# A change to a kernel

A Trainium2 kernel in raw Bass. Each change is traced through the code before it is run; then its result is given, and at the end why.

## The inputs

From the reference program:

~~~python
D_MODEL = 1024
BATCH = 1
SEQ = 256
DEPTH = 2
NORM_EPS = 1e-6
D_FF = 2816
FFN_RES_SCALE = 0.5
A_HEADS = 8
A_HEAD_DIM = 64
A_PATTERNS = ((128, 1), (512, 4), (2048, 16))
A_BLOCK = 128
B_HEADS = 4
B_HEAD_DIM = 128
B_CONV = 4
B_CHUNK = 64
C_D_INNER = 2 * D_MODEL
C_HEAD_DIM = 64
C_HEADS = C_D_INNER // C_HEAD_DIM
C_GROUPS = 4
C_STATE = 128
C_CONV = 4
C_CHUNK = 64
A_WIDTH = A_HEADS * A_HEAD_DIM
B_WIDTH = B_HEADS * B_HEAD_DIM
EVEN_IN = 3 * A_WIDTH + 4 * B_WIDTH + 2 * B_HEADS
C_XBC = C_D_INNER + 2 * C_GROUPS * C_STATE
ODD_IN = C_D_INNER + C_XBC + C_HEADS
N_EVEN = (DEPTH + 1) // 2
N_ODD = DEPTH // 2
CTX_LEN = 256
GRID_W = 64
N_MIXERS = 3
DA_HEADS = 8
DA_HEAD_DIM = 64
DA_V_DIM = 2 * DA_HEAD_DIM
ROPE_F = DA_HEAD_DIM // 4
ROPE_THETA = 10000.0
Q_BLOCK = 128
FN_GROUPS = 8
FN_GROUP_DIM = D_MODEL // FN_GROUPS
HY_ORDER = 2
HY_EMB = 33
HY_BANDS = (HY_EMB - 1) // 2
HY_FILTER_HIDDEN = 64
HY_SIN_FREQ = 1.0
HY_FAST_DECAY = 0.3
HY_SLOW_DECAY = 1.5
TOP_K = 2
def setup_inputs(seed=0):
    out = dict(first_inputs(seed))
    for name, value in second_inputs(seed + 1).items():
        if name != "x":
            out[name + "_2"] = value
    return out
def setup_inputs(seed=0):
    import zlib
    import numpy as np
    out = dict(_drawn_inputs(seed))
    spreads = {}
    factors = {'odd_conv_b': 3.726,
     'ada_b_2': 2.765,
     'norm1_g_2': 8.0,
     'norm2_g_2': 7.253,
     'attn_lq1_2': 64.0,
     'attn_lk1_2': 64.0,
     'attn_lq2_2': 5.387,
     'attn_lk2_2': 4.903,
     'attn_subln_g_2': 8.0,
     'fnet_b_o_2': 59.048,
     'final_g_2': 8.131}
    for name, (base, spread) in spreads.items():
        noise = np.random.default_rng([zlib.crc32(name.encode()), seed]).standard_normal(out[name].shape)
        drawn = base * np.exp(spread * noise) if base else spread * noise
        out[name] = jnp.asarray(drawn.astype(out[name].dtype))
    for name, factor in factors.items():
        out[name] = (out[name] * factor).astype(out[name].dtype)
    return out
~~~

## The kernel

This version passes the check below. Parts that the changes do not touch are left out, as marked.

~~~python
from contextlib import ExitStack
import concourse.bass as bass
from concourse import mybir
F32 = mybir.dt.float32
F32R = mybir.dt.float32r
I32 = mybir.dt.int32
U32 = mybir.dt.uint32
ALU = mybir.AluOpType
ACT = mybir.ActivationFunctionType
AX_X = mybir.AxisListType.X
P = 128
TOKENS = 256
TB = TOKENS // P
DM = 1024
DC = DM // P
BANK = 512
# ... lines 17 to 21 left out
GRAN = SLOT // 2
SPLITS = 4
# ... lines 24 to 37 left out
N_EXPERTS = 8
MOE_SLOTS = 3 * DM * FF2 // (P * SLOT)
MAX_EXTRA = 3
# ... lines 41 to 63 left out
class Count:
# ... lines 65 to 68 left out
    def __call__(self, sem, k=1):
        self.at[sem.name] = self.at.get(sem.name, 0) + k
        return self.last(sem)
# ... lines 72 to 75 left out
    def last(self, sem, back=0):
        v = self.at.get(sem.name, 0) - back
        return v if self.block is None else v + self.block * self.per[sem.name]
# ... lines 79 to 95 left out
    for tb in range(TB):
# ... lines 97 to 103 left out
    for tb in range(TB):
# ... lines 105 to 112 left out
    for tb in range(TB):
# ... lines 114 to 119 left out
def build_block_kernel(nc, t, const, out):
    ctx = ExitStack()
    with ctx:
# ... lines 123 to 127 left out
        w_hi = sb("w_hi", [P, SPLITS, GRAN], F32R)
        w_lo = sb("w_lo", [P, SPLITS, GRAN], F32R)
        act_hi = sb("act_hi", [P, 16, TOKENS], F32R)
        act_lo = sb("act_lo", [P, 16, TOKENS], F32R)
        h = sb("h", [P, TB, DM])
        xn = sb("xn", [P, TB, DM])
        xt = sb("xt", [P, 2 * DM])
        sg = sb("sg", [P, 2 * BANK])
        hp = sb("hp", [P, 2 * BANK])
        wbc = sb("wbc", [P, DM])
# ... lines 138 to 146 left out
        rt = sb("rt", [P, 16])
        rstd = sb("rstd", [P, 16])
        modt = sb("modt", [P, 64])
        eid = sb("eid", [1, 13], I32)
        ssq = sb("ssq", [P, 16])
# ... lines 152 to 159 left out
        ps = ctx.enter_context(nc.psum_tensor("ps", [P, 8, BANK], F32))
# ... lines 161 to 166 left out
        def banks(b, k=1):
            return ps[:, b:b + k, :].rearrange("p b n -> p (b n)")
# ... lines 169 to 173 left out
        gran_used = sem("gran_used")
        dve_link = sem("dve_link")
# ... lines 176 to 191 left out
        br_done = sem("br_done")
        bt_done = sem("bt_done")
        hh_done = sem("hh_done")
        ht_done = sem("ht_done")
        nhi_done = sem("nhi_done")
# ... lines 197 to 199 left out
        act_sum = sem("act_sum")
# ... lines 201 to 318 left out
        def plan_up(w, n0, width, split=True):
# ... lines 320 to 482 left out
        def _(sp):
# ... lines 484 to 488 left out
            def load(s):
                src, chunks, width, _ = slots[s]
# ... lines 491 to 495 left out
            for s in range(n_slots):
                if s in row_loads:
# ... lines 498 to 500 left out
                    sp.dma_start(wbc[:], row.partition_broadcast(P)).then_inc(wbc_in, 16)
# ... lines 502 to 527 left out
            for tb in range(TB):
                sp.wait_ge(fin, n(fin))
                sp.dma_start(out[0, tb * P:(tb + 1) * P, :], xn[:, tb, :]).then_inc(out_done, 16)
            sp.wait_ge(out_done, n(out_done, 32))
        @block.gpsimd
        def _(pool):
            n = Count()
            def modulation(l):
# ... lines 536 to 541 left out
                for j in range(24):
                    n(ada_sum, 4 if l == 0 and j < 8 else 2)
                    if j + 2 < 24:
                        pool.wait_ge(ada_sum, n.last(ada_sum))
                        load(j + 2)
            def link(ins):
                ins.then_inc(rope_link, 1)
                pool.wait_ge(rope_link, n(rope_link))
# ... lines 550 to 596 left out
            link(pool.tensor_scalar(rstd[:, 4:6], ssq[:, 4:6], 1.0 / DM, EPS, ALU.mult, ALU.add))
            pool.tensor_tensor(rstd[:, 4:6], rstd[:, 4:6], w8(47, 1).to_broadcast([P, TB]), ALU.pow).then_inc(da_rstd, 1)
# ... lines 599 to 604 left out
            for i, (x, at) in enumerate(((da_k, 2), (xn, 0))):
# ... lines 606 to 609 left out
            for u in range(TB * DA_HEADS):
                pool.wait_ge(da_oc, u + 1)
                link(pool.tensor_tensor(rstd[:, u:u + 1], ssq[:, u:u + 1], rt[:, u:u + 1], ALU.add))
                pool.tensor_tensor(rstd[:, u:u + 1], rstd[:, u:u + 1], w8(47, 1), ALU.pow).then_inc(da_rstd, 1)
# ... lines 614 to 616 left out
            for k in range(2):
                c = slice(4 * k, 4 * k + 4)
# ... lines 619 to 646 left out
            for k in range(2):
                for tb in range(TB):
                    at = pos_i[:, 2 * k + tb:2 * k + tb + 1]
                    pool.indirect_dma_start(out=every_in, out_offset=bass.IndirectOffsetOnAxis(ap=at, axis=0),
                                            in_=xn[:, tb, :], in_offset=None).then_inc(rows_moved, 16)
# ... lines 652 to 660 left out
            last = pool.value_load(eid[0:1, 12:13], min_val=N_EXPERTS - 1, max_val=N_EXPERTS + MAX_EXTRA - 1)
            pool.wait_ge(rows_back, last * 16)
# ... lines 663 to 687 left out
        def granule(s, j):
            _, chunks, width, _ = slots[s]
            return chunks // 2, width, j * (chunks // 2) * width
        def nw(l, j):
            return colv[:, V_NW + 48 * l + 8 * j:V_NW + 48 * l + 8 * j + 8]
        def grans(width):
            return 4 if width == BANK else 2
        @block.scalar
        def _(act):
            n = Count()
            gp = [0]
            ahead = [0]
            def hi(k):
                for g in range(gp[0] + ahead[0], gp[0] + k):
                    s = g // 2
                    if g % 2 == 0:
                        act.wait_ge(w_landed[s % RING], n.ring(16 * (s // RING + 1)))
                    c, width, o = granule(s, g % 2)
                    if g >= SPLITS:
                        act.wait_ge(gran_used, n.gran(g - SPLITS + 1))
                    act.activation(w_hi[:, g % SPLITS, 0:c * width], w_raw[:, s % RING, o:o + c * width],
                                   ACT.Copy).then_inc(hi_done, 1)
                gp[0] += k
                ahead[0] = 0
            def hi_ahead(k):
                hi(k)
                gp[0] -= k
                ahead[0] = k
            def sqrt_stats(k):
                act.wait_ge(ms_done, n(ms_done))
                act.activation(rt[:, 0:k], ms[:, 0:k], ACT.Sqrt).then_inc(rt_done, 1)
            def sum_squares(src, waits=None):
                for tb in range(TB):
                    if waits:
                        act.wait_ge(*waits[tb])
                    act.activation(xn[:, tb, :], src(tb), ACT.Square, accum_out=ssq[:, tb:tb + 1]).then_inc(sq_done, 1)
                sqrt_stats(TB)
            def split_banks(rounds=1, scale=None):
                for r in range(rounds):
                    for b in range(4):
                        act.wait_ge(tp_done, n(tp_done))
                        c = 8 * r + 2 * b
                        if scale is None:
                            act.activation(act_hi[:, c:c + 2, :], ps[:, 4 + b, :].rearrange("p (c n) -> p c n", c=2),
                                           ACT.Copy).then_inc(ahi_done, 1)
                            continue
                        for i in range(2):
                            ins = act.activation(act_hi[:, c + i, :], ps[:, 4 + b, i * TOKENS:(i + 1) * TOKENS], ACT.Copy,
                                                 scale=scale(c + i))
                        ins.then_inc(ahi_done, 1)
            def h_split(tb, half, col, bank):
                act.wait_ge(ht_done, n(ht_done))
                for i in range(4):
                    c = 4 * half + i
                    ins = act.activation(act_hi[:, c, tb * P:(tb + 1) * P], ps[:, bank + i // 2, (i % 2) * P:(i % 2 + 1) * P], ACT.Copy,
                                         scale=col[:, c:c + 1])
                    if i % 2:
                        ins.then_inc(nhi_done, 1)
            def post_sums(tb):
                if tb == 0:
# ... lines 748 to 754 stand in the diff
                for tb in range(TB):
                    if after_post:
                        act.wait_ge(hh_done, n(hh_done, 2))
                    ins = act.activation(xn[:, tb, :], h[:, tb, :], ACT.Square, accum_out=ssq[:, 2 + tb:3 + tb])
                ins.then_inc(act_sum, 1)
                act.wait_ge(act_sum, n(act_sum))
                act.activation(rt[:, 2:4], ssq[:, 2:4], ACT.Sqrt, bias=epsc[:, 0:1], scale=1.0 / DM).then_inc(bt_done, 1)
            tail_end = [0]
            def boundary(col, late):
                tail_end[0] = gp[0]
                act.activation(epsc[:, 1:2], epsc[:, 0:1], ACT.Sqrt)
                post_sums(0)
                hi(2)
                h_split(0, 0, col, 6)
                post_sums(1)
                h_split(0, 1, col, late)
                hi(2)
                h_split(1, 0, col, 6)
                h_split(1, 1, col, 2)
                pre_sums()
                act.activation(epsc[:, 1:2], epsc[:, 0:1], ACT.Silu)
            def start(col, late=0):
                act.wait_ge(boot, BOOT)
                act.wait_ge(rows_c, 1)
                hi(2)
                h_split(0, 0, col, 6)
                h_split(0, 1, col, late)
                hi(2)
                h_split(1, 0, col, 6)
                h_split(1, 1, col, 2)
                pre_sums(after_post=False)
                act.activation(epsc[:, 1:2], epsc[:, 0:1], ACT.Silu)
            def y_high(tb, base, bank, scale, shift):
                t = slice(tb * P, (tb + 1) * P)
                act.wait_ge(tp_done, n.last(tp_done) + 1)
                for c in range(4):
                    ins = act.activation(lat_y[:, c, t], ps[:, bank, c * P:(c + 1) * P], ACT.Identity,
                                         scale=modv[:, scale + c:scale + c + 1], bias=modv[:, shift + c:shift + c + 1])
                ins.then_inc(act_link, 1)
                act.wait_ge(act_link, n(act_link))
                act.activation(act_hi[:, base:base + 4, t], lat_y[:, 0:4, t], ACT.Copy).then_inc(ahi_done, 1)
                act.wait_ge(xt_done, n(xt_done))
                act.activation(act_hi[:, base + 4:base + 8, t], lat_y[:, 4:8, t], ACT.Copy).then_inc(ahi_done, 1)
                n(tp_done, 2)
            def to_attention():
                tail_end[0] = gp[0]
# ... lines 801 to 821 left out
            def context(i):
                if i == 1:
                    act.wait_ge(ctx_in, 16)
                    for tb in range(TB):
                        act.activation(xn[:, tb, :], ctx_x[:, tb, :], ACT.Square, accum_out=ssq[:, 4 + tb:5 + tb]).then_inc(sq_done, 1)
                if i == len(steps(FF1)):
                    act.wait_ge(mod_red, CTX_EVICTED)
                    for b in range(4):
                        act.activation(act_hi[:, 2 * b:2 * b + 2, :], ctx_y[:, 2 * b:2 * b + 2, :], ACT.Copy).then_inc(ahi_done, 1)
            def gated(ff, tbs=TB, beside=None, scaled=False, led=False):
                s = steps(ff)
                def hidden(i):
                    c = s[i][1] // P
                    act.wait_ge(hid_t, n(hid_t))
                    src = banks(6, tbs)[:, 0:c * tbs * P].rearrange("p (c n) -> p c n", c=c)
                    base = 8 + 4 * (i % 2)
                    act.activation(act_hi[:, base:base + c, 0:tbs * P], src, ACT.Copy).then_inc(hhi_done, 1)
                for i, (_, width) in enumerate(s):
                    per = grans(width)
# ... lines 841 to 847 left out
                    act.wait_ge(gran_used, n.gran(gp[0] - per))
# ... lines 849 to 852 left out
                    if scaled:
                        for tb in range(tbs):
                            ins = act.activation(sg[:, tb * BANK:tb * BANK + width], ps[:, 4 + tb, 0:width], ACT.Silu,
                                                 scale=rn[:, tb:tb + 1])
                        ins.then_inc(silu_done, 1)
                    else:
                        act.activation(sg[:, 0:tbs * BANK].rearrange("p (b n) -> p b n", b=tbs)[:, :, 0:width],
                                       ps[:, 4:4 + tbs, 0:width], ACT.Silu).then_inc(silu_done, 1)
# ... lines 861 to 867 left out
            def even():
                base = gp[0] - 4
                ends = [4, 8, 12, 14, 18, 22, 26, 30]
                def out(k):
                    j = EV_ORDER[k]
                    act.wait_ge(gran_used, base + ends[k])
# ... lines 874 to 900 left out
                def exps(i):
                    act.wait_ge(at_mx, n(at_mx))
                    for tb, k in ((0, slice(0, P)), (1, slice(P, 3 * P))):
                        ins = act.activation(a_s[:, i % 2, k], a_s[:, i % 2, k], ACT.Exp,
                                             bias=w8(30 + i % 2, 2)[:, tb:tb + 1], accum_out=w8(32 + i % 2, 2)[:, tb:tb + 1])
# ... lines 906 to 922 left out
                def head_squares(bank, at_col, trash):
                    for i in range(B_HEADS):
                        ins = act.activation(trash[:, i, :], ps[:, bank, i * P:(i + 1) * P], ACT.Square,
                                             accum_out=ssq[:, at_col + i:at_col + i + 1])
# ... lines 927 to 960 left out
                act.activation(rt[:, 0:16], ssq[:, 0:16], ACT.Sqrt, bias=epsc[:, 0:1]).then_inc(ev_rt, 1)
# ... lines 962 to 1008 left out
            def odd():
                base = gp[0] - 4
                ends = [4, 8, 10, 14, 18, 22, 26, 30, 34, 38, 42]
                def out(k):
                    j = OD_ORDER[k]
                    act.wait_ge(gran_used, base + ends[k])
# ... lines 1015 to 1057 left out
                def squares(g, T):
                    act.wait_ge(og_yz, 2 * g + T + 1)
                    act.activation(o_xdt[:, T, :], o_z[:, T, g * BANK:(g + 1) * BANK], ACT.Square,
                                   accum_out=ssq[:, 2 * g + T:2 * g + T + 1]).then_inc(act_link, 1)
                    n(act_link)
                def root(k, count):
                    act.wait_ge(act_link, n.last(act_link))
                    act.activation(rt[:, k:k + count], ssq[:, k:k + count], ACT.Sqrt, bias=epsc[:, 0:1],
                                   scale=C_GROUPS / C_INNER).then_inc(og_rt, 1)
                def normed(g, T):
                    act.wait_ge(og_r, min(g, 3) + 1 + (T if g == 3 else 0))
                    y = o_z[:, T, g * BANK:(g + 1) * BANK]
                    act.activation(y, y, ACT.Copy, scale=rstd[:, 2 * g + T:2 * g + T + 1]).then_inc(og_n, 1)
# ... lines 1071 to 1175 left out
            def diff_attention():
                base = gp[0] - 4
                def out(j, dst, bank, tbs, scale=1.0):
                    act.wait_ge(gran_used, base + 4 * (j + 1))
                    act.activation(dst, ps[:, bank:bank + tbs, :], ACT.Copy, scale=scale).then_inc(proj_out, 1)
                def q_copies(i):
                    for b in (2 * i, 2 * i + 1):
                        act.wait_ge(da_turned, TURNED_K + b + 1)
                        act.activation((hp if i else sg)[:, (b % 2) * BANK:(b % 2 + 1) * BANK], ps[:, b, :], ACT.Copy).then_inc(da_qc, 1)
# ... lines 1185 to 1201 left out
                def exps(u):
# ... lines 1203 to 1205 left out
                    for k in range(2):
                        ins = act.activation(xt[:, 1024 * (u % 2) + 512 * k:1024 * (u % 2) + 512 * k + 512],
                                             ps[:, 2 * (u % 2) + k, :], ACT.Exp,
                                             bias=w8(40)[:, 2 * (u % 2) + k:2 * (u % 2) + k + 1],
                                             accum_out=ms[:, 2 * u + k:2 * u + k + 1])
# ... lines 1211 to 1216 left out
                def square(u):
                    act.wait_ge(da_o, u + 1)
                    act.activation(da_sq[:, u, :], ps[:, 6 + u % 2, 0:P], ACT.Square, accum_out=ssq[:, u:u + 1]).then_inc(da_oc, 1)
                def o_high(head):
                    act.wait_ge(da_turned, TURNED_Q + head + 1)
                    act.activation(act_hi[:, head, :], ps[:, 5, 0:TOKENS], ACT.Copy, scale=w8(45, 1)).then_inc(ahi_done, 1)
# ... lines 1223 to 1236 left out
            def half_root(tb, sem, count=1):
                act.wait_ge(sem, n(sem, count))
                act.activation(xn[:, tb, :], h[:, tb, :], ACT.Square, accum_out=ssq[:, tb:tb + 1]).then_inc(act_sum, 1)
                act.wait_ge(act_sum, n(act_sum))
                act.activation(rt[:, tb:tb + 1], ssq[:, tb:tb + 1], ACT.Sqrt, bias=epsc[:, 0:1], scale=1.0 / DM).then_inc(bt_done, 1)
            def fourier():
# ... lines 1243 to 1252 left out
                for b in range(4):
                    act.wait_ge(ft_x, n(ft_x))
                    act.activation(act_hi[:, 2 * b:2 * b + 2, :], ps[:, b, :].rearrange("p (c n) -> p c n", c=2), ACT.Copy).then_inc(ft_c, 1)
                hi(4)
            def experts():
                def gathered():
                    for k in range(2):
                        act.wait_ge(mo_xc, n(mo_xc))
                        act.activation(act_hi[:, 4 * k:4 * k + 4, 0:P], mo_xe[k].rearrange("p (c n) -> p c n", c=4),
# ... lines 1262 to 1265 left out
                act.activation(xt[:, 0:DM], banks(0, 2), ACT.Copy).then_inc(ro_act, 1)
                half_root(1, h_ready)
                act.activation(epsc[:, 1:2], epsc[:, 0:1], ACT.Exp)
                for tb in range(TB):
                    act.wait_ge(ro_dve, 4 if tb else 1)
                    act.activation(xn[:, tb, :], h[:, tb, :], ACT.Copy, scale=rstd[:, tb:tb + 1]).then_inc(ro_act, 1)
# ... lines 1272 to 1274 left out
                act.activation(wbc[:], banks(2, 2), ACT.Copy).then_inc(ro_act, 1)
# ... lines 1276 to 1278 left out
                with act.Fori(0, n_blocks) as b:
                    start_blocks(n, b)
                    before = gp[0]
                    def beside(i):
                        if i == EVICT_AT:
                            act.wait_ge(gran_used, n.gran(before))
                            act.activation(mo_ye, banks(0, 2), ACT.Copy).then_inc(mo_y, 1)
                        if i == FF_STEPS:
                            act.wait_ge(gran_used, n.gran(gp[0] - 8))
# ... lines 1288 to 1318 left out
        def _(dve):
            n = Count()
            gp = [0]
            ahead = [0]
            def link(ins):
                ins.then_inc(dve_link, 1)
                dve.wait_ge(dve_link, n(dve_link))
            layer, credit, at_sum = [None], [0], [0]
            def accumulate(l, i):
# ... lines 1328 to 1339 left out
                else:
                    dve.wait_ge(ada_sum, n.last(ada_sum))
                    dve.scalar_tensor_tensor(dst, w, x, dst, ALU.mult, ALU.add).then_inc(ada_sum, 1)
                n(ada_sum)
            def lo(k):
                for g in range(gp[0] + ahead[0], gp[0] + k):
                    s = g // 2
                    c, width, o = granule(s, g % 2)
                    dve.wait_ge(hi_done, n.gran(g + 1))
                    dve.tensor_tensor(w_lo[:, g % SPLITS, 0:c * width], w_raw[:, s % RING, o:o + c * width],
                                      w_hi[:, g % SPLITS, 0:c * width].bitcast(F32), ALU.subtract).then_inc(lo_done, 1)
                    if layer[0] is not None and at_sum[0] < (48 if layer[0] else 64):
                        credit[0] += SUM_RATE[layer[0]]
                        if credit[0] >= 1:
                            credit[0] -= 1
                            accumulate(layer[0], at_sum[0])
                            at_sum[0] += 1
                gp[0] += k
                ahead[0] = 0
            def lo_ahead(k):
                lo(k)
                gp[0] -= k
                ahead[0] = k
            def inverse_rms(k, scale):
                dve.tensor_scalar(ms[:, 0:k], ssq[:, 0:k], scale, EPS, ALU.mult, ALU.add).then_inc(ms_done, 1)
                dve.wait_ge(rt_done, n(rt_done))
                link(dve.reciprocal(rstd[:, 0:k], rt[:, 0:k]))
            def split_banks(rounds=1, scale=None):
                for r in range(rounds):
                    for b in range(4):
                        dve.wait_ge(ahi_done, n(ahi_done))
                        c = 8 * r + 2 * b
                        if scale is None:
                            dve.tensor_tensor(act_lo[:, c:c + 2, :], ps[:, 4 + b, :].rearrange("p (c n) -> p c n", c=2),
                                              act_hi[:, c:c + 2, :].bitcast(F32), ALU.subtract).then_inc(alo_done, 1)
                            continue
                        for i in range(2):
                            ins = dve.scalar_tensor_tensor(act_lo[:, c + i, :], ps[:, 4 + b, i * TOKENS:(i + 1) * TOKENS], scale(c + i),
                                                           act_hi[:, c + i, :].bitcast(F32), ALU.mult, ALU.subtract)
# ... lines 1379 to 1381 left out
            def xn_half(tb):
                link(half_rstd(tb))
                dve.tensor_scalar(xn[:, tb, :], h[:, tb, :], rstd[:, tb:tb + 1], None, ALU.mult).then_inc(xn_done, 1)
            def y_scaled(tb, bank, scale, shift):
                dve.wait_ge(tp_done, n(tp_done, 2))
                for c in range(4, 8):
                    ins = dve.tensor_scalar(lat_y[:, c, tb * P:(tb + 1) * P], ps[:, bank + 1, (c - 4) * P:(c - 3) * P],
                                            mod(scale)(c), mod(shift)(c), ALU.mult, ALU.add)
                ins.then_inc(xt_done, 1)
            def y_low(tb, base):
                t = slice(tb * P, (tb + 1) * P)
                for k in (0, 4):
                    dve.wait_ge(ahi_done, n(ahi_done))
                    dve.tensor_tensor(act_lo[:, base + k:base + k + 4, t], lat_y[:, k:k + 4, t],
                                      act_hi[:, base + k:base + k + 4, t].bitcast(F32), ALU.subtract).then_inc(alo_done, 1)
                n(alo_done, 2)
            def h_split(tb, half, col, bank):
                for i in range(4):
                    c = 4 * half + i
                    if i % 2 == 0:
                        dve.wait_ge(nhi_done, n(nhi_done))
                    ins = dve.scalar_tensor_tensor(act_lo[:, c, tb * P:(tb + 1) * P], ps[:, bank + i // 2, (i % 2) * P:(i % 2 + 1) * P], col[:, c:c + 1],
# ... lines 1404 to 1432 stand in the diff
                h_split(1, 1, col, 2)
                next_rstd()
            def start(col, late=0):
                lo(2)
                h_split(0, 0, col, 6)
                h_split(0, 1, col, late)
                lo(2)
                h_split(1, 0, col, 6)
                h_split(1, 1, col, 2)
                next_rstd()
            def gated(ff, tbs=TB, beside=None, scaled=False, sums=None, windows=None, row=False, led=False):
                s = steps(ff)
                def hidden(i):
                    c = s[i][1] // P
                    dve.wait_ge(hhi_done, n(hhi_done))
                    src = banks(6, tbs)[:, 0:c * tbs * P].rearrange("p (c n) -> p c n", c=c)
                    base = 8 + 4 * (i % 2)
                    dve.tensor_tensor(act_lo[:, base:base + c, 0:tbs * P], src,
                                      act_hi[:, base:base + c, 0:tbs * P].bitcast(F32), ALU.subtract).then_inc(hlo_done, 1)
                for i, (_, width) in enumerate(s):
                    per = grans(width)
# ... lines 1454 to 1461 left out
                    up_end = gp[0]
# ... lines 1463 to 1467 left out
                    dve.wait_ge(gran_used, n.gran(up_end))
                    if scaled:
                        for tb in range(tbs):
                            at = slice(tb * BANK, tb * BANK + width)
                            ins = dve.scalar_tensor_tensor(hp[:, at], ps[:, 6 + tb, 0:width], rn[:, tb:tb + 1], sg[:, at], ALU.mult, ALU.mult)
                        ins.then_inc(hid_done, 1)
                    else:
                        view = [x[:, 0:tbs * BANK].rearrange("p (b n) -> p b n", b=tbs)[:, :, 0:width] for x in (hp, sg)]
                        dve.tensor_tensor(view[0], view[1], ps[:, 6:6 + tbs, 0:width], ALU.mult).then_inc(hid_done, 1)
# ... lines 1477 to 1501 left out
                ins.then_inc(mod_red, 1)
                n(mod_red)
            def context(i):
                if i == CONTEXT_AT:
                    dve.wait_ge(da_rstd, 1)
                    for tb in range(TB):
                        dve.tensor_scalar(xn[:, tb, :], ctx_x[:, tb, :], rstd[:, 4 + tb:5 + tb], None, ALU.mult).then_inc(xn_done, 1)
                if i == len(steps(FF1)):
                    for b in range(4):
                        dve.wait_ge(ahi_done, n(ahi_done))
                        dve.tensor_tensor(act_lo[:, 2 * b:2 * b + 2, :], ctx_y[:, 2 * b:2 * b + 2, :],
                                          act_hi[:, 2 * b:2 * b + 2, :].bitcast(F32), ALU.subtract).then_inc(alo_done, 1)
                    n(alo_done, 4)
                    n(sq_done, TB)
            def row_diag(col, dst=sg):
                dve.tensor_tensor(dst[:].rearrange("p (c n) -> p c n", c=DC), bc_mid(ident, DC), bc(col, P),
                                  ALU.mult).then_inc(diag_done, 1)
            def row_taken(bank):
                dve.wait_ge(bc_ready, n(bc_ready))
# ... lines 1521 to 1531 stand in the diff
                lo(1)
                y_low(0, 8)
                y_scaled(1, 2, MOD_A1, MOD_B1)
                y_low(1, 8)
            def to_dense():
                end = gp[0]
                row_taken(6)
                dve.wait_ge(br_done, BR_ATTN)
                add_half(0, 0).then_inc(h_first, 1)
                lo(1)
                xn_half(0)
                lo(1)
                y_scaled(0, 6, MOD_A2, MOD_B2)
                y_low(0, 0)
                dve.wait_ge(gran_used, end)
                add_half(1, 0).then_inc(h_ready, 1)
                xn_half(1)
                lo(2)
                y_scaled(1, 0, MOD_A2, MOD_B2)
                y_low(1, 0)
            def scaled(dst, src, col):
                return dve.tensor_tensor(dst, src, bc(col, P), ALU.mult)
# ... lines 1554 to 1557 left out
            def even():
# ... lines 1559 to 1576 left out
                def head_out(i):
                    dve.wait_ge(at_pv, n(at_pv))
                    link(dve.reciprocal(w8(34 + i % 2, 2), w8(32 + i % 2, 2)))
                    for tb in range(TB):
                        ins = dve.tensor_scalar(xn[:, tb, i * A_DIM:(i + 1) * A_DIM], ps[:, 7, 384 + tb * A_DIM:384 + (tb + 1) * A_DIM],
# ... lines 1582 to 1587 left out
                def col(i, T):
                    return w8(i)[:, 4 * T:4 * T + 4]
                def rows(T, k):
                    return rstd[:, 8 * T + 4 * k:8 * T + 4 * k + 4]
# ... lines 1592 to 1613 left out
                link(dve.reciprocal(w8(0), w8(0)))
# ... lines 1615 to 1619 left out
                link(dve.reciprocal(rstd[:, 0:16], rt[:, 0:16]))
                q_part = rstd[:, 0:16].rearrange("p (t k) -> p t k", t=TB)[:, :, 0:4]
# ... lines 1622 to 1625 left out
                scaled(d_kb[0], d_kn[0], col(0, 0))
                scaled(d_qn[0], heads(0), rows(0, 0))
                scaled(d_qn[1], heads(1), rows(1, 0)).then_inc(ev_n, 1)
                scaled(d_kb[1], d_kn[1], col(0, 1))
# ... lines 1630 to 1634 left out
                for T in range(TB):
                    dve.tensor_tensor(d_A[T], bc_mid(tri, 4), bc(col(1, T), P), ALU.mult).then_inc(dl_lg, 1)
                scaled(d_vb[0], heads(2), col(0, 0))
                scaled(d_vb[1], heads(3), col(0, 1)).then_inc(ev_v, 1)
                dve.wait_ge(sv_out, n(sv_out))
                dve.wait_ge(ev_n, 1)
                scaled(d_kd, d_kn[0], col(5, 0))
                scaled(d_qd, d_qn[1], col(4, 1)).then_inc(ev_n, 1)
                scaled(d_kbg, d_kb[1], col(4, 1))
# ... lines 1644 to 1676 left out
                for i in range(2):
                    dve.wait_ge(ahi_done, n(ahi_done))
                    dve.tensor_tensor(act_lo[:, 2 * i:2 * i + 2, :], ps[:, 6 + i, :].rearrange("p (c n) -> p c n", c=2),
                                      act_hi[:, 2 * i:2 * i + 2, :].bitcast(F32), ALU.subtract).then_inc(alo_done, 1)
                dve.wait_ge(dl_ws, 1)
                dve.tensor_tensor(d_vn[1], d_U, heads(2), ALU.subtract).then_inc(dl_vn, 1)
                for T in range(TB):
                    dve.wait_ge(ev_rt, 2 + T)
                    r = rstd[:, 4 * T:4 * T + 4]
                    link(dve.reciprocal(r, rt[:, 4 * T:4 * T + 4]))
# ... lines 1687 to 1691 left out
                for T in range(TB):
# ... lines 1693 to 1695 left out
                    dve.tensor_tensor(act_lo[:, 4:8, at], ps[:, 6 + T, :].rearrange("p (c n) -> p c n", c=4),
                                      act_hi[:, 4:8, at].bitcast(F32), ALU.subtract).then_inc(alo_done, 1)
# ... lines 1698 to 1700 left out
            def odd():
# ... lines 1702 to 1718 left out
                def weighted_x(g):
                    cols = slice(g * BANK, (g + 1) * BANK)
# ... lines 1721 to 1723 left out
                    dve.tensor_tensor(eight(o_xdt[:, 1, :]), eight(o_x[:, 1, cols]), bc(of(T_DT, 1, g), C_DIM), ALU.mult).then_inc(og_x, 1)
# ... lines 1725 to 1731 left out
                def skip(g, T):
                    x = o_x[:, T, g * BANK:(g + 1) * BANK]
                    dve.tensor_tensor(eight(x), eight(x), bc(m_dskip[:, 8 * g:8 * g + 8], C_DIM), ALU.mult).then_inc(dve_link, 1)
# ... lines 1735 to 1738 left out
                def gate(g, T):
                    cols = slice(g * BANK, (g + 1) * BANK)
                    x = o_x[:, T, cols]
                    dve.wait_ge(dve_link, n.last(dve_link))
# ... lines 1743 to 1747 left out
                    dve.tensor_tensor(o_z[:, T, cols], o_z[:, T, cols], x, ALU.mult).then_inc(og_yz, 1)
                def inverse_root(k, count):
                    dve.wait_ge(og_rt, n(og_rt))
                    dve.reciprocal(rstd[:, k:k + count], rt[:, k:k + count]).then_inc(og_r, 1)
# ... lines 1752 to 1850 left out
            def mod_columns(l):
                v = V_ADAB + 48 * l
                dve.wait_ge(mod_red, n.last(mod_red))
# ... lines 1854 to 1867 left out
            def add_half(tb, bank, half=None):
                cols = slice(0, DM) if half is None else slice(BANK * half, BANK * half + BANK)
                link(dve.tensor_tensor(xn[:, tb, cols], banks(bank + 2 * tb, 2)[:, cols], wbc[:, cols], ALU.mult))
                return dve.tensor_tensor(h[:, tb, cols], h[:, tb, cols], xn[:, tb, cols], ALU.add)
            def half_rstd(tb):
                dve.wait_ge(bt_done, n(bt_done))
                return dve.reciprocal(rstd[:, tb:tb + 1], rt[:, tb:tb + 1])
            def diff_attention():
# ... lines 1876 to 1918 left out
                dve.wait_ge(gran_used, gp[0])
# ... lines 1920 to 1932 left out
            def fourier():
                end = gp[0]
                def table(tb):
                    link(half_rstd(tb))
                    dve.tensor_scalar(f_w[:, tb, :], f_l[:, tb, :], rstd[:, tb:tb + 1], None, ALU.mult).then_inc(ft_w, 1)
                dve.wait_ge(br_done, BR_DENSE)
# ... lines 1939 to 1945 left out
                dve.wait_ge(gran_used, end)
# ... lines 1947 to 1953 left out
                for k in range(2):
                    dve.wait_ge(ft_c, 4 * k + 4)
                    first = f_z[:, 4 * k:4 * k + 4, 0]
                    dve.tensor_tensor(first, first, f_b16[:, 4 * k:4 * k + 4], ALU.add).then_inc(ft_w, 1)
                for b in range(4):
                    dve.wait_ge(ft_c, 8 + b + 1)
                    dve.tensor_tensor(act_lo[:, 2 * b:2 * b + 2, :], ps[:, b, :].rearrange("p (c n) -> p c n", c=2),
                                      act_hi[:, 2 * b:2 * b + 2, :].bitcast(F32), ALU.subtract).then_inc(ft_lo, 1)
# ... lines 1962 to 1972 left out
            def experts():
                end = gp[0]
                dve.wait_ge(br_done, BR_FNET)
# ... lines 1976 to 1978 left out
                dve.wait_ge(gran_used, end)
# ... lines 1980 to 2006 left out
                def gather_half(k):
                    dve.wait_ge(mo_x, n(mo_x))
                    for c in range(4):
                        cols = slice(c * P, (c + 1) * P)
# ... lines 2011 to 2016 left out
                def gathered_low(k):
                    dve.wait_ge(mo_xh, n(mo_xh))
                    dve.tensor_tensor(act_lo[:, 4 * k:4 * k + 4, 0:P], mo_xe[k].rearrange("p (c n) -> p c n", c=4),
                                      act_hi[:, 4 * k:4 * k + 4, 0:P].bitcast(F32), ALU.subtract).then_inc(mo_xl, 1)
# ... lines 2021 to 2042 left out
                for k in range(2):
                    gather_half(k)
                    dve.wait_ge(mo_xc, n.last(mo_xc) + k + 1)
# ... lines 2046 to 2051 left out
                def fetched_scaled(tb):
                    y = y_first[:, tb, :]
                    dve.wait_ge(mo_link, 2 + 2 * tb)
                    dve.tensor_tensor(y, y, wbc[:], ALU.mult).then_inc(mo_link, 1)
# ... lines 2056 to 2076 left out
                last = dve.value_load(eid[0:1, 12:13], min_val=N_EXPERTS - 1, max_val=N_EXPERTS + MAX_EXTRA - 1)
                first_gran, first_ahead, first_at = gp[0], ahead[0], dict(n.at)
                with dve.Fori(0, last) as b:
# ... lines 2080 to 2083 left out
                gp[0], ahead[0], n.at = first_gran, first_ahead, first_at
                start_blocks(n, last)
# ... lines 2086 to 2090 left out
                for nh in range(2):
                    cols = slice(nh * BANK, (nh + 1) * BANK)
                    dve.tensor_tensor(mo_ye[:, cols], ps[:, nh, :], wbc[:, cols], ALU.mult).then_inc(mo_end_y, 1)
                for nh in range(2):
                    cols = slice(nh * BANK, (nh + 1) * BANK)
                    for tb in range(TB):
                        dve.wait_ge(mo_end_c, n(mo_end_c))
                        ins = dve.tensor_tensor(h[:, tb, cols], h[:, tb, cols], ps[:, LAST_BANK[nh][tb], :], ALU.add)
                        if nh:
                            ins.then_inc(h_ready, 1)
                for tb in range(TB):
                    link(half_rstd(tb))
                    dve.scalar_tensor_tensor(xn[:, tb, :], h[:, tb, :], rstd[:, tb:tb + 1], fin_g, ALU.mult, ALU.mult).then_inc(fin, 1)
# ... lines 2104 to 2136 left out
        def _(pe):
            n = Count()
            gp = [0]
            def three(out_ap, chunk, cols, g, o, width, start, stop):
                hi, lo = act_hi[:, chunk, cols], act_lo[:, chunk, cols]
                whi, wlo = w_hi[:, g % SPLITS, o:o + width], w_lo[:, g % SPLITS, o:o + width]
                pe.matmul(out_ap, hi, whi, start=start, stop=False)
                pe.matmul(out_ap, lo, whi, start=False, stop=False)
                return pe.matmul(out_ap, hi, wlo, start=False, stop=stop)
            def up(k, outs, between=None, ready=None):
                last = sum(granule(g // 2, 0)[0] for g in range(gp[0], gp[0] + k))
                chunk = 0
                for g in range(gp[0], gp[0] + k):
                    c, width, _ = granule(g // 2, g % 2)
                    pe.wait_ge(lo_done, n.gran(g + 1))
                    for i in range(c):
                        if ready is not None and chunk % 4 == 0:
                            pe.wait_ge(ready, n(ready))
                        for base, cols, bank in outs:
                            ins = three(ps[:, bank, 0:width], base + chunk, cols, g, i * width, width,
                                        chunk == 0, chunk == last - 1)
                        chunk += 1
                    ins.then_inc(gran_used, 1)
                    if between:
                        between(g - gp[0])
                gp[0] += k
            def h_transposes(tb, half, bank, first=False):
                if not first:
                    pe.wait_ge(hh_done, n(hh_done))
                for i in range(4):
                    c = 4 * half + i
                    ins = pe.transpose(ps[:, bank + i // 2, (i % 2) * P:(i % 2 + 1) * P], h[:, tb, c * P:(c + 1) * P], ident)
                ins.then_inc(ht_done, 1)
            def lead(bank, first=False):
                for tb in range(TB):
                    for k in range(4):
# ... lines 2173 to 2182 stand in the diff
                            h_transposes(1, 0, 6, first)
                            h_transposes(1, 1, 2, first)
                gp[0] += 4
            def down(chunks, first=False, final=False, tbs=TB, alo=False, bank=0, ready=None):
                for i, chunk in enumerate(chunks):
                    g = gp[0] + i
                    pe.wait_ge(lo_done, n.gran(g + 1))
                    if alo and i % 2 == 0:
                        pe.wait_ge(alo_done, n(alo_done))
                    if ready is not None and i % 2 == 0:
                        pe.wait_ge(ready, n(ready))
                    for tb in range(tbs):
                        for nh in range(2):
                            ins = three(ps[:, bank + 2 * tb + nh, :], chunk, slice(tb * P, tb * P + P), g, nh * BANK, BANK,
                                        first and i == 0, final and i == len(chunks) - 1)
                    ins.then_inc(gran_used, 1)
                gp[0] += len(chunks)
            def tail(chunks, free=None, act_low=None, bank=0, beside=None):
                for tb in range(TB):
                    if act_low:
                        pe.wait_ge(*act_low[tb])
                    for k, chunk in enumerate(chunks):
                        g = gp[0] + k
                        pe.wait_ge(lo_done, g + 1)
                        for nh in range(2):
                            ins = three(ps[:, bank + 2 * tb + nh, :], chunk, slice(tb * P, tb * P + P), g, nh * BANK, BANK, False, k == 3)
                        if tb:
                            ins.then_inc(gran_used, 1)
                        elif k == 3:
                            ins.then_inc(br_done, 1)
# ... lines 2213 to 2216 left out
                gp[0] += 4
            def turn_half(tb, bank):
                pe.wait_ge(xn_done, n(xn_done))
                for c in range(DC):
                    ins = pe.transpose(ps[:, bank + c // 4, (c % 4) * P:(c % 4 + 1) * P], xn[:, tb, c * P:(c + 1) * P], ident)
                    if c % 4 == 3:
                        ins.then_inc(tp_done, 1)
            def to_attention():
                for k in range(4):
                    g = gp[0] + k
                    c, width, _ = granule(g // 2, g % 2)
                    pe.wait_ge(lo_done, g + 1)
                    pe.wait_ge(alo_done, n(alo_done))
                    for i in range(c):
                        for tb in range(TB):
                            three(ps[:, 4 + tb, 0:width], 2 * k + i, slice(tb * P, tb * P + P), g, i * width, width,
# ... lines 2233 to 2239 left out
                gp[0] += 4
            def lead_half(tb, base, bank, beside=None):
                for k in range(4):
                    g = gp[0] + k
                    c, width, _ = granule(g // 2, g % 2)
# ... lines 2245 to 2247 left out
                    for i in range(c):
                        ins = three(ps[:, bank + tb, 0:width], base + 2 * k + i, slice(tb * P, tb * P + P), g, i * width, width,
                                    k == 0 and i == 0, k == 3 and i == 1)
                    if tb:
                        ins.then_inc(gran_used, 1)
                    if beside:
                        beside(k)
            def to_dense():
# ... lines 2256 to 2258 left out
                gp[0] += 4
            def gated(ff, tbs=TB, beside=None, scaled=False, closing=None, sums=None, windows=None, row=False, ready=None, led=False):
                s = steps(ff)
                last = len(s) - 1
                blocks = [slice(tb * P, tb * P + P) for tb in range(tbs)]
                def hidden(i):
                    c = s[i][1] // P
                    pe.wait_ge(hid_done, n(hid_done))
                    for k in range(c):
                        for tb in range(tbs):
                            o = (k * tbs + tb) * P
                            ins = pe.transpose(banks(6, tbs)[:, o:o + P], hp[:, tb * BANK + k * P:tb * BANK + k * P + P], ident)
# ... lines 2271 to 2273 left out
                late = tbs == 1
# ... lines 2275 to 2277 left out
                for i, (_, width) in enumerate(s):
                    per = grans(width)
# ... lines 2280 to 2285 left out
                    if i or not (scaled or led):
                        up(per, [(0, b, 4 + k) for k, b in enumerate(blocks)], first_hidden if late and i == 1 else None,
# ... lines 2288 to 2293 left out
                    if row and i == 0:
                        pe.wait_ge(silu_done, n.last(silu_done) + 1)
# ... lines 2296 to 2298 left out
                    if i < last:
                        if i:
                            down(chunks(i - 1), i == 1, tbs=tbs)
                        if i or not late:
                            hidden(i)
                n(silu_done)
                if windows and last in windows:
                    n(mod_red)
                early = 1 if tbs == TB else 2
                rest = chunks(last - 1) + chunks(last)
                down(rest[0:early], tbs=tbs)
                hidden(last)
# ... lines 2311 to 2319 left out
            def row_broadcast(src=sg, bank=6):
# ... lines 2321 to 2324 left out
            def even():
                blocks = [slice(tb * P, tb * P + P) for tb in range(TB)]
# ... lines 2327 to 2498 left out
            def odd():
# ... lines 2500 to 2553 left out
                def half_down(chunks, tb, skip=0):
                    for k, chunk in enumerate(chunks):
# ... lines 2556 to 2560 left out
                        if tb:
                            ins.then_inc(gran_used, 1)
# ... lines 2563 to 2675 left out
            def turn_sums(l, nb):
# ... lines 2677 to 2679 left out
                pe.wait_ge(silu_done, n.last(silu_done) + 1)
# ... lines 2681 to 2684 left out
            def turn_context(w):
                pe.wait_ge(silu_done, n.last(silu_done) + 1)
# ... lines 2687 to 2946 left out
~~~

## The check

Each version is built for the chip and then run in the instruction-level simulator with its race detector on. The run must end, and the outputs must be finite and agree with the reference within bounds. A version can fail by a data race, a semaphore race, a deadlock, NaN or inf, wrong values, a read of memory that it has not written, or a refusal by the build. The simulator fills memory that was never written with NaN and refuses most reads of bytes that still belong to an earlier tile.

## Change 1, to the kernel above

~~~diff
--- before.py
+++ after.py
@@ -748,7 +748,7 @@
                     act.wait_ge(br_done, n(br_done))
                 else:
                     act.wait_ge(gran_used, tail_end[0])
-                act.activation(xn[:, tb, :], banks(2 * tb, 2), ACT.Square, accum_out=ssq[:, tb:tb + 1]).then_inc(act_sum, 1)
+                act.activation(sg[:], banks(2 * tb, 2), ACT.Square, accum_out=ssq[:, tb:tb + 1]).then_inc(act_sum, 1)
                 act.wait_ge(act_sum, n(act_sum))
                 act.activation(rt[:, tb:tb + 1], ssq[:, tb:tb + 1], ACT.Sqrt, bias=epsc[:, 0:1], scale=1.0 / DM).then_inc(bt_done, 1)
             def pre_sums(after_post=True):
@@ -1404,29 +1404,34 @@
                                                    act_hi[:, c, tb * P:(tb + 1) * P].bitcast(F32), ALU.mult, ALU.subtract)
                     if i % 2:
                         ins.then_inc(nlo_done, 1)
-            def add_post(tb, factor):
+            def add_post(tb, factor, tail_end):
+                if tb == 0:
+                    dve.wait_ge(br_done, n(br_done))
+                else:
+                    dve.wait_ge(gran_used, tail_end)
+                for k in range(2):
+                    cols = slice(k * BANK, (k + 1) * BANK)
+                    dve.scalar_tensor_tensor(xn[:, tb, cols], ps[:, 2 * tb + k, :], factor, wbc[:, cols],
+                                             ALU.mult, ALU.mult).then_inc(dve_link, 1)
+                n(dve_link, 2)
                 dve.wait_ge(bt_done, n(bt_done))
                 link(dve.reciprocal(rstd[:, tb:tb + 1], rt[:, tb:tb + 1]))
                 for k in range(2):
                     cols = slice(k * BANK, (k + 1) * BANK)
-                    dve.scalar_tensor_tensor(xn[:, tb, cols], ps[:, 2 * tb + k, :], rstd[:, tb:tb + 1], wbc[:, cols],
-                                             ALU.mult, ALU.mult).then_inc(dve_link, 1)
-                for k in range(2):
-                    cols = slice(k * BANK, (k + 1) * BANK)
-                    dve.wait_ge(dve_link, n(dve_link))
-                    dve.scalar_tensor_tensor(h[:, tb, cols], xn[:, tb, cols], factor, h[:, tb, cols],
+                    dve.scalar_tensor_tensor(h[:, tb, cols], xn[:, tb, cols], rstd[:, tb:tb + 1], h[:, tb, cols],
                                              ALU.mult, ALU.add).then_inc(hh_done, 1)
             def next_rstd():
                 dve.wait_ge(bt_done, n(bt_done))
                 dve.reciprocal(rn[:], rt[:, 2:4]).then_inc(rs_done, 1)
                 dve.wait_ge(rs_done, n(rs_done))
             def boundary(factor, col, late):
+                tail_end = gp[0]
                 dve.wait_ge(wbc_in, n(wbc_in, 16))
-                add_post(0, factor)
+                add_post(0, factor, tail_end)
                 lo(1)
                 h_split(0, 0, col, 6)
                 lo(1)
-                add_post(1, factor)
+                add_post(1, factor, tail_end)
                 h_split(0, 1, col, late)
                 lo(2)
                 h_split(1, 0, col, 6)
@@ -1521,11 +1526,12 @@
                 dve.tensor_copy(wbc[:], banks(bank, 2)).then_inc(row_read, 1)
                 dve.wait_ge(row_read, n(row_read))
             def to_attention(factor):
+                tail_end = gp[0]
                 dve.wait_ge(wbc_in, n(wbc_in, 16))
-                add_post(0, factor)
+                add_post(0, factor, tail_end)
                 lo(2)
                 xn_half(0)
-                add_post(1, factor)
+                add_post(1, factor, tail_end)
                 lo(1)
                 y_scaled(0, 0, MOD_A1, MOD_B1)
                 xn_half(1)
@@ -2173,10 +2179,17 @@
                         g = gp[0] + k
                         c, width, _ = granule(g // 2, g % 2)
                         pe.wait_ge(lo_done, g + 1)
+                        pe.wait_ge(nhi_done, n(nhi_done))
+                        out_ap, cols = ps[:, bank + tb, 0:width], slice(tb * P, tb * P + P)
+                        for i in range(c):
+                            high, o = act_hi[:, 2 * k + i, cols], i * width
+                            pe.matmul(out_ap, high, w_hi[:, g % SPLITS, o:o + width], start=k == 0 and i == 0, stop=False)
+                            pe.matmul(out_ap, high, w_lo[:, g % SPLITS, o:o + width], start=False, stop=False)
                         pe.wait_ge(nlo_done, n(nlo_done))
                         for i in range(c):
-                            ins = three(ps[:, bank + tb, 0:width], 2 * k + i, slice(tb * P, tb * P + P), g, i * width, width,
-                                        k == 0 and i == 0, k == 3 and i == 1)
+                            o = i * width
+                            ins = pe.matmul(out_ap, act_lo[:, 2 * k + i, cols], w_hi[:, g % SPLITS, o:o + width], start=False,
+                                            stop=k == 3 and i == 1)
                         if tb:
                             ins.then_inc(gran_used, 1)
                         if tb == 0 and k == 1:
~~~

### Trace

1. The hunks in order.
- ACT `post_sums`: the discarded Square output moves from `xn[:, tb, :]` to `sg[:]` (both [128, 1024] fp32). The read of `banks(2 * tb, 2)` and its waits stay.
- DVE `add_post`: new waits on `br_done` (tb 0) and `gran_used` (tb 1). The two `scalar_tensor_tensor` reads of `ps[:, 2 * tb + k, :]` move ahead of `wait_ge(bt_done, ...)`. `factor` and `rstd` swap places, and the per-half `dve_link` waits become `n(dve_link, 2)`.
- DVE `boundary` and `to_attention`: `tail_end = gp[0]` is taken and passed on.
- PE `lead`: a new wait on `nhi_done`; `three` is split into hi·whi and hi·wlo before the `nlo_done` wait and lo·whi after it. Banks are `bank + tb`.

2. Old order of the readers of banks 0 to 3. ACT waits `br_done`, then reads `banks(0, 2)` in the Square, which increments `act_sum` on completion. ACT waits `act_sum`, then Sqrt increments `bt_done`. The old DVE code waited `bt_done`, ran the reciprocal, and only then read `ps[:, 2 * tb + k, :]`. The chain Square → `act_sum` → Sqrt → `bt_done` → DVE read was the line that kept the two engines apart on those banks.

3. New order for tb 0. PE `tail` increments `br_done` on the last matmul of `k == 3`, tb 0, into bank `bank + 1`. ACT runs `act.wait_ge(br_done, n(br_done))` and then reads banks 0 and 1, 1024 fp32 columns over all 128 partitions. DVE runs `dve.wait_ge(br_done, n(br_done))` and then reads `ps[:, 0, :]` and `ps[:, 1, :]`, also all 128 partitions. Is there any wait between the ACT read and the DVE reads? DVE's earlier waits in `boundary` are `wbc_in` and `br_done`; neither is incremented by the Square. ACT's waits before the Square do not name `dve_link`. The first link from ACT to DVE is `bt_done`, which now comes after both DVE reads. Both engines are released by one increment and touch banks 0 and 1 in all four quadrants with nothing between them.

4. Does read against read matter? The Trainium skill, PSUM — Partial Sum Buffer, states that two different engines on one bank and quadrant at once raise a collision error, a ScalarE read with a VectorE read included, and that colliding readers mostly get wrong data. Its rule is to guard by bank and quadrant with a semaphore. The check lists a PSUM bank conflict under data races. The pair in step 3 is such a conflict, and it is unordered on every schedule.

5. Same question for tb 1. `tail` increments `gran_used` on each tb 1 granule, the fourth bringing it to the `gp[0]` that follows `gp[0] += 4`. ACT waits `gran_used >= tail_end[0]` and reads banks 2 and 3. DVE waits `gran_used >= tail_end` and reads `ps[:, 2, :]` and `ps[:, 3, :]`. Is there an indirect order? Before `add_post(1)`, DVE waited `nhi_done` in `h_split(0, 0)`, which ACT increments before `post_sums(1)`. That covers ACT work earlier than the Square only, so banks 2 and 3 carry a second unordered pair.

6. The DVE count of `br_done`. DVE's `n(br_done)` starts at 0 and gives 1, 2, 3 and so on per `add_post(0)`. ACT counts the same way in `post_sums(0)`, which pairs with each `add_post(0)` through `bt_done`. The later DVE waits use the constants `BR_ATTN`, `BR_DENSE`, `BR_FNET` and do not touch the counter. The left-out lines hide whether another ACT or DVE line counts `br_done`; on the printed lines the values match. DVE's `gp[0]` at the entry of `boundary` mirrors ACT's `tail_end[0] = gp[0]`, both taken before `lo`/`hi` advance it.

7. `dve_link` counts. With the counter at v, the two writes of `xn` raise the semaphore to v+1 and v+2, and `n(dve_link, 2)` records that. `link(reciprocal)` raises it to v+3 and waits for v+3. That value needs all three increments, so both `xn` halves and `rstd[:, tb]` are complete before the `h` update reads them. The total per call is 3, equal to the old 1 + 2, so later waits keep their values.

8. The new write to `sg[:]`. The last reader in `gated` is DVE's product into `hp`, which increments `hid_done`. PE waits `hid_done` in `hidden(last)` before the tail matmuls, and ACT waits `br_done` from the tail, so that read is finished. Two Squares write `sg` in turn; `act.wait_ge(act_sum, ...)` after the first separates them. The next Silu into `sg` follows the `act_sum` wait of `post_sums(1)`. `row_diag` and `row_broadcast` also use `sg` by default; their call sites are left out and are not judged.

9. The earlier DVE write of `xn[:, tb, cols]`. ACT's `post_sums` no longer writes `xn`, which removes that pair. ACT's `pre_sums` writes `xn[:, tb, :]` after `wait_ge(hh_done, n(hh_done, 2))`, and `hh_done` rides on the DVE instructions that read `xn`. Earlier users of `xn` in the mixers precede the tail that PE closes with `br_done`; those lines are partly left out.

10. Arithmetic and operands. Old: h += (ps · rstd · wbc) · factor. New: h += (ps · factor · wbc) · rstd. The two agree up to rounding. The first instruction has one PSUM input, an immediate scalar and one SBUF input; the second has two SBUF inputs from partition 0 and a [128, 1] pointer scalar. Both forms are legal.

11. PE `lead`, count of `nhi_done`. ACT's `h_split` increments at i = 1 and 3, so four calls give 8 per boundary. `lead` waits once per (tb, k), 2 × 4 = 8. For tb 0, k 0 the value 1 covers chunks 0 and 1, and `2 * k + i` is 0 and 1. For tb 0, k 2 the value 3 covers chunks 4 and 5 from `h_split(0, 1)`. For tb 1, k 3 the value 8 covers chunks 6 and 7 of tb 1. The counts line up, provided left-out lines add no other increments. No cycle forms: values 1 to 4 need transposes (0, 0) and (0, 1), which `nlo_done` needed at the same points, and values 5 to 8 need (1, 0) and (1, 1), issued at tb 0, k 1.

12. PE flags. `start` is set only on the first matmul of k 0, i 0, and `stop` only on the last lo·whi of k 3, i 1. Each chunk still gets three products. `gran_used` rides on the last matmul of the granule, and the Trainium skill, TensorE: Matmul & The Clock Gate, states that matmuls finish in program order, so `w_lo` is released after its reads. Writes to `bank + tb` may now start before `nlo_done`; DVE's `h_split` then reads banks 6 and 7, `late` and `late + 1`, or 2 and 3 while ACT has moved on. The value of `bank` is left out; with `late` 0 the `4 + tb` banks read by Silu would not overlap.

13. Weighing. The counts of `dve_link`, `nhi_done` and `br_done` close, and the arithmetic is unchanged. The fault of steps 3 to 5 is certain on every schedule: ACT's Square and DVE's product read the same PSUM banks after the same increment, first on banks 0 and 1 at the first `boundary`. The unseen `sg` users rank below it and would be of the same kind. The version is expected to stop on a PSUM bank conflict reported as a data race.

Verdict before the run: it fails with a data race (chance of passing: 14 in 100).

### Result

The version failed with a data race.

~~~text
PsumBankConflict: PSUM bank conflict (core 0): Activation READ(ps) and the earlier DVE READ(ps) both use PSUM bank 0, partitions 0-31, and nothing orders them: the earlier instruction is DVE instruction #110 and engine Activation is only synchronized with DVE instructions through #103.
Prior Instruction I-4720 : DVE TensorScalarPtr wait:S[br_done]>=1 out=[dt.float32@xn_set:[[2048, 128], [1, 512]]] in=[dt.float32@ps_set:[[4096, 128], [1, 512]], 0.5, dt.float32@wbc_set:[[1024, 128], [1, 512]]] op0=AluOpType.mult reverse0=False op1=AluOpType.mult reverse1=False apply_transpose=False is_tensor_scalar_addr=False is_scalar_tensor_tensor=True is_tensor_tensor_scan=False negate_second_output=False  update:S[dve_link]++1
Current Instruction I-1862 : ACT Activation wait:S[br_done]>=1 out=[dt.float32@sg_set:[[1024, 128], [1, 1024]], dt.float32@ssq_set:[[16, 128], [1, 1]]] in=[dt.float32@ps_set:[[4096, 128], [1, 1024]], 0, 1, 0] func=ActivationFunctionType.Square  update:S[act_sum]++1
~~~

## Trying a fix

Steps 3 to 5 found this. DVE `I-4720` (#110), `wait:S[br_done]>=1`, and ACT `I-1862`, `wait:S[br_done]>=1`, both read PSUM bank 0; ACT is synchronized only through DVE #103. A repair needs Square-to-product order for both blocks. `bt_done`, which DVE already counts, can carry it.

~~~diff
--- before.py
+++ after.py
@@ -749,7 +749,8 @@
                 else:
                     act.wait_ge(gran_used, tail_end[0])
-                act.activation(sg[:], banks(2 * tb, 2), ACT.Square, accum_out=ssq[:, tb:tb + 1]).then_inc(act_sum, 1)
-                act.wait_ge(act_sum, n(act_sum))
+                act.activation(sg[:], banks(2 * tb, 2), ACT.Square, accum_out=ssq[:, tb:tb + 1]).then_inc(bt_done, 1)
+                act.wait_ge(bt_done, n(bt_done))
                 act.activation(rt[:, tb:tb + 1], ssq[:, tb:tb + 1], ACT.Sqrt, bias=epsc[:, 0:1], scale=1.0 / DM).then_inc(bt_done, 1)
+                n(bt_done)
             def pre_sums(after_post=True):
                 for tb in range(TB):
@@ -760,4 +761,5 @@
                 act.wait_ge(act_sum, n(act_sum))
                 act.activation(rt[:, 2:4], ssq[:, 2:4], ACT.Sqrt, bias=epsc[:, 0:1], scale=1.0 / DM).then_inc(bt_done, 1)
+                n(bt_done)
             tail_end = [0]
             def boundary(col, late):
@@ -1240,4 +1242,5 @@
                 act.wait_ge(act_sum, n(act_sum))
                 act.activation(rt[:, tb:tb + 1], ssq[:, tb:tb + 1], ACT.Sqrt, bias=epsc[:, 0:1], scale=1.0 / DM).then_inc(bt_done, 1)
+                n(bt_done)
             def fourier():
                 act.activation(epsc[:, 1:2], epsc[:, 0:1], ACT.Sqrt)
@@ -1410,4 +1413,5 @@
                 else:
                     dve.wait_ge(gran_used, tail_end)
+                dve.wait_ge(bt_done, n(bt_done))
                 for k in range(2):
                     cols = slice(k * BANK, (k + 1) * BANK)
~~~

In `post_sums` the Square and the Sqrt each raise `bt_done` by one, and `add_post` waits for each in turn, so the bank reads follow the Square while the Sqrt may still run beside the products. `pre_sums` and `half_root` now keep the ACT count. The risk is a left-out `bt_done` increment or constant wait, or a hidden user of `sg`; both look less likely than not. Chance of passing: 74 in 100.

The patched version passed the check.

The pass agrees with the cause, and the patch cures the fault for both blocks; the patched version was not run on a chip. Its cost is the overlap of Square and products. Square-to-product order was not the only possible repair: a wait that puts ACT's Square after DVE's products would also order the pair. ACT's Square already follows `br_done` or `gran_used`, so `add_post`'s own waits on them are redundant behind the added `bt_done` wait. The ACT count of `bt_done` rested on left-out lines holding no other increments before the last `post_sums`. No hunk was tested alone.

## Why change 1 failed

The rule is in the message and in the Trainium skill, PSUM — Partial Sum Buffer, which agree: two engines need an order on one bank and quadrant, even for two reads. The original kernel had the same two reads; `dve.wait_ge(bt_done, n(bt_done))` ahead of DVE's read protected them.

A chip would be harmed when the reads overlap: that page reports a collision error and mostly wrong read data.

The trace in hindsight. Step 3 decided it, and step 4 supplied the read-against-read rule; both hold on those points. One sentence of step 4 is false: the check as printed does not list a PSUM bank conflict under data races, it names only a data race; the result shows that such a conflict is reported as one. The message confirms step 6's value for the first boundary (`br_done` >= 1 on both engines). Step 5's second pair on banks 2 and 3 was not reached; the patched version lacks it, since the added `bt_done` wait serves both tb. Steps 6, 8, 9, 11 and 12 rested partly on left-out lines. The `sg` doubt of step 8 was open when the first run stopped; the patched version still writes its Square to `sg[:]` and passed, so the check found no fault there. The split in `lead` (steps 11 and 12) stayed in and passed with it.

To carry over. When a PSUM read or write is moved ahead of a wait, list every other engine that reads or writes the same bank in the same 32-partition quadrant and check that a semaphore chain still orders each pair, in either direction. Both waiting on the producer's semaphore is not enough, even for two reads.
